# A change to a kernel

A Trainium2 kernel in Tile. Each change is traced through the code before it is run; then its result is given, and at the end why.

## The inputs

From the reference program:

~~~python
D_MODEL = 1024
BATCH = 1
SEQ = 512
DEPTH = 2
DEC_BATCH = 8
DEC_SEQ = 8
PAST_LEN = 4096
PAGE_SIZE = 128
N_POOL_LAYERS = (DEPTH + 1) // 2
N_GDN_LAYERS = DEPTH // 2
POOL_WINDOWS = (2, 4, 8, 16)
N_POOL_GROUPS = len(POOL_WINDOWS)
POOL_GROUP_DIM = D_MODEL // N_POOL_GROUPS
POOL_BUF = max(POOL_WINDOWS) - 1
GDN_K_HEADS = 8
GDN_V_HEADS = 16
GDN_HEAD_K = 128
GDN_HEAD_V = 128
GDN_QK_DIM = GDN_K_HEADS * GDN_HEAD_K
GDN_V_DIM = GDN_V_HEADS * GDN_HEAD_V
GDN_CONV_DIM = 2 * GDN_QK_DIM + GDN_V_DIM
GDN_IN_DIM = GDN_CONV_DIM + GDN_V_DIM + 2 * GDN_V_HEADS
CONV_WIDTH = 4
CHUNK = 64
D_FF = -(-8 * D_MODEL // (3 * 256)) * 256
EPS = 1e-6
kernel_name = 'hybrid_pool_gdn_decoder_step'
_drawn_inputs = setup_inputs
def setup_inputs(seed: int = 0) -> dict:
    key = jax.random.key(seed)
    ks = jax.random.split(key, 20)
    f32 = jnp.float32
    nrm = lambda k, s: jax.random.normal(k, s, f32)
    dt = jnp.exp(jax.random.uniform(ks[13], (N_GDN_LAYERS, GDN_V_HEADS), f32,
                                    jnp.log(0.001), jnp.log(0.1)))
    return {
        'x_prompt': nrm(ks[0], (BATCH, SEQ, D_MODEL)),
        'x_sample': nrm(ks[1], (DEC_BATCH, DEC_SEQ, D_MODEL)),
        'state_pool': nrm(ks[2], (N_POOL_LAYERS, DEC_BATCH, POOL_BUF, D_MODEL)),
        'state_gdn_conv': nrm(ks[3], (N_GDN_LAYERS, DEC_BATCH, CONV_WIDTH - 1, GDN_CONV_DIM)),
        'state_gdn_rec': 0.1 * nrm(ks[4], (N_GDN_LAYERS, DEC_BATCH, GDN_V_HEADS, GDN_HEAD_K, GDN_HEAD_V)),
        'norm_mix_pre': 1.0 + 0.05 * nrm(ks[5], (DEPTH, D_MODEL)),
        'norm_mix_post': 1.0 + 0.05 * nrm(ks[6], (DEPTH, D_MODEL)),
        'norm_ffn_pre': 1.0 + 0.05 * nrm(ks[7], (DEPTH, D_MODEL)),
        'norm_ffn_post': 1.0 + 0.05 * nrm(ks[8], (DEPTH, D_MODEL)),
        'pool_w': nrm(ks[9], (N_POOL_LAYERS, N_POOL_GROUPS, POOL_GROUP_DIM, POOL_GROUP_DIM)) * POOL_GROUP_DIM ** -0.5,
        'pool_scale': 1.0 + 0.1 * nrm(ks[10], (N_POOL_LAYERS, D_MODEL)),
        'gdn_w_in': nrm(ks[11], (N_GDN_LAYERS, D_MODEL, GDN_IN_DIM)) * D_MODEL ** -0.5,
        'gdn_conv_w': nrm(ks[12], (N_GDN_LAYERS, CONV_WIDTH, GDN_CONV_DIM)) * CONV_WIDTH ** -0.5,
        'gdn_a_log': jnp.log(jax.random.uniform(ks[14], (N_GDN_LAYERS, GDN_V_HEADS), f32, 1.0, 16.0)),
        'gdn_dt_bias': dt + jnp.log(-jnp.expm1(-dt)),
        'gdn_o_norm': 1.0 + 0.05 * nrm(ks[15], (N_GDN_LAYERS, GDN_HEAD_V)),
        'gdn_w_out': nrm(ks[16], (N_GDN_LAYERS, GDN_V_DIM, D_MODEL)) * GDN_V_DIM ** -0.5,
        'ffn_w_in': nrm(ks[17], (DEPTH, D_MODEL, 2 * D_FF)) * D_MODEL ** -0.5,
        'ffn_w_out': nrm(ks[18], (DEPTH, D_FF, D_MODEL)) * D_FF ** -0.5,
    }
def setup_inputs(seed=0):
    import zlib
    import numpy as np
    out = dict(_drawn_inputs(seed))
    spreads = {}
    factors = {}
    for name, (base, spread) in spreads.items():
        noise = np.random.default_rng([zlib.crc32(name.encode()), seed]).standard_normal(out[name].shape)
        drawn = base * np.exp(spread * noise) if base else spread * noise
        out[name] = __import__('jax').numpy.asarray(drawn.astype(out[name].dtype))
    for name, factor in factors.items():
        out[name] = (out[name] * factor).astype(out[name].dtype)
    return out
~~~

## The kernel

This version passes the check below. Parts that the changes do not touch are left out, as marked.

~~~python
import collections
import heapq
import random
from contextlib import ExitStack
import concourse.bass as bass
import concourse.tile as tile
from concourse import mybir
from concourse.masks import make_identity
from concourse._compat import with_exitstack
F32 = mybir.dt.float32
F32R = mybir.dt.float32r
I32 = mybir.dt.int32
# ... lines 13 to 17 left out
P = 128
D = 1024
NC = D // P
# ... lines 21 to 23 left out
SMP = NB * NT
T = SEQ + SMP
Half = collections.namedtuple("Half", "i o n")
HALVES = (Half(0, 0, 256), Half(1, 256, 320))
EVEN = (Half(0, 0, 288), Half(1, 288, 288))
EV = 288
KQ = NC // 2
# ... lines 31 to 37 left out
KH = 8
VH = 16
# ... lines 40 to 42 left out
SPANS = SEQ // P
SP1 = SPANS + 1
# ... lines 45 to 51 left out
class Plan:
    LAT = {"PE": 55.0, "ACT": 36.0, "DVE": 36.0, "POOL": 70.0, "SP": 60.0}
    ENGINES = ("PE", "ACT", "DVE", "POOL", "SP")
# ... lines 55 to 66 left out
        self.gone, self.ends, self.home, self.after = set(), set(), {}, {}
# ... lines 68 to 94 left out
    def region(ap):
# ... lines 96 to 98 left out
        if ap.space == DRAM:
            lo = ap.offset
            hi = lo + sum(s * (c - 1) for s, c in dims) + 1
            return lo, hi, 1
# ... lines 103 to 123 left out
    @staticmethod
    def rows(ap):
        n = list(ap.ap)[0][1]
        return 32 if n <= 32 else 64 if n <= 64 else 128
    def cost(self, eng, method, out, ins, k):
        n = self.size(out)
# ... lines 130 to 136 stand in the diff
            if ins[0].dtype != F32:
                t = 0.4375 * n + 6.5
            elif method == "transpose":
                t = max(n / 1.2 + 2, 62.0)
            else:
                t = 2 * (n / 1.2 + 4.5)
# ... lines 143 to 147 left out
        if eng == "ACT":
            extra = 93 * sum(self.is_ap(k.get(w)) for w in ("scale", "bias")) + (100 if "accum_out" in k else 0)
            t = 0.833 * max(n, 16) + (170 if ps else 205) + extra
            return t - 102, t
        if eng == "POOL":
            if method in ("memset", "tensor_copy"):
                t = 0.85 * n + (100 if method == "memset" else 183)
            elif method == "affine_select":
# ... lines 156 to 172 left out
    def put(self, method, calls, a, k):
# ... lines 174 to 180 left out
        for x in ins + outs:
            if x.space == PSUM:
                self.holds.setdefault(x.tensor.name, set()).add(i)
# ... lines 184 to 231 left out
    def finish(self):
# ... lines 233 to 240 left out
        for i in range(n - 1, -1, -1):
            e = ops[i][7]
            hold, done = ops[i][1][e]
# ... lines 244 to 275 left out
    def backward(self, order, times):
        ops, succ = self.ops, self.succ
        n = len(ops)
        eng, start, span, hold, then = [None] * n, [0.0] * n, [0.0] * n, [0.0] * n, {}
        for (i, e), (t, end) in zip(reversed(order), reversed(times)):
# ... lines 281 to 297 left out
        for _ in range(n):
# ... lines 299 to 304 left out
            for j in ops[i][4]:
                if eng[j] == e == "PE":
                    by = hold[j]
                else:
                    by = self.LAT[e] + (ops[j][1]["SP"][1] if eng[j] == "SP" else span[j])
# ... lines 310 to 314 left out
    def forward(self, rank):
# ... lines 316 to 322 left out
        mode, dma = {}, 0.0
# ... lines 324 to 375 left out
        while todo:
# ... lines 377 to 399 left out
            if e == "POOL":
# ... lines 401 to 410 left out
            elif e == "DVE" and port["POOL"] > t + 300:
# ... lines 412 to 416 left out
            hold, done = ops[i][1][e]
            m = ops[i][5]
            if m and m != mode.get(e):
                if e in mode:
                    change = self.TURN[e][abs(m - mode[e]) > 500]
                    hold, done = hold + change, done + change
                mode[e] = m
            if e == "PE":
                note(t, ops[i][6])
                done += hold * (fast - 1)
                hold *= fast
            taken[i] = True
            todo -= 1
            if e == "DVE" and ops[i][8] or e == "POOL" and ops[i][9] != "memset":
                other = port["POOL" if e == "DVE" else "DVE"]
                late = max(other - 130.0 - t, 0.0)
                hold, done = hold + late, done + late
                if e == "DVE" or ops[i][9] == "tensor_tensor":
                    port[e] = t + done
# ... lines 436 to 443 stand in the diff
                still[name] -= 1
                quiet[name] = max(quiet.get(name, 0.0), end)
            for j in succ[i]:
                at = t + hold if ops[j][7] == e == "PE" else end + self.LAT[ops[j][7]]
                when[j] = max(when[j], at)
# ... lines 449 to 473 left out
):
    nc = tc.nc
    plan = Plan(tc)
    PE, ACT, DVE, POOL, SP = (plan.engine(**{name: real}) for name, real in (
        ("PE", nc.tensor), ("ACT", nc.scalar), ("DVE", nc.vector), ("POOL", nc.gpsimd), ("SP", nc.sync)))
    EITHER = plan.engine(DVE=nc.vector, POOL=nc.gpsimd)
    mult, add, sub = ALU.mult, ALU.add, ALU.subtract
    def pool(name, bufs=1, space=None, stack=ctx):
        kw = {} if space is None else {"space": space}
        return stack.enter_context(tc.tile_pool(name=name, bufs=bufs, **kw))
    cst = pool("cst")
    hp = pool("hp")
    dp = pool("dp", space=DRAM)
    epsd = cst.tile([P, 2], F32, name="epsd")
    POOL.memset(epsd[:, 0:1], EPS)
    POOL.memset(epsd[:, 1:2], P * EPS)
    eps_c = epsd[:, 0:1]
    epsq_c = epsd[:, 1:2]
    warm = cst.tile([P, 1], F32, name="warm")
    ACT.activation(warm, eps_c, AF.Sqrt)
    ident = cst.tile([P, P], F32, name="ident")
    make_identity(nc, ident)
    ones = cst.tile([P, P], F32, name="ones")
    POOL.memset(ones, 1.0)
    t_le = cst.tile([P, P], F32, name="t_le")
    POOL.affine_select(t_le, ones, [[1, P]], ALU.is_ge, 0.0, base=0, channel_multiplier=-1)
    rcnt = cst.tile([P, 16], F32, name="rcnt")
    for t in range(16):
        POOL.memset(rcnt[:, t:t + 1], 1.0 / (t + 1))
    plan.start()
    plan.idle = ones
    seqm2 = cst.tile([P, NB], F32, name="seqm2")
    for h in range(2):
        sm = seqm2[h * SMP:(h + 1) * SMP]
        POOL.affine_select(sm, ones[:SMP, :NB], [[-NT, NB]], ALU.is_ge, 0.0, base=0, channel_multiplier=1)
        POOL.affine_select(sm, sm, [[NT, NB]], ALU.is_ge, 0.0, base=NT - 1, channel_multiplier=-1)
    seqm = seqm2[:SMP]
    prm = cst.tile([P, 73], F32, name="prm")
    cwt = cst.tile([P, P], F32, name="cwt")
# ... lines 513 to 519 left out
    og_d = dp.tile([VH, P, T], F32, name="og_d")
    z_d = dp.tile([VH, P, T], F32, name="z_d")
    gc_d = dp.tile([VH, SEQ], F32, name="gc_d")
    y_d = [dp.tile([NC, P, h.n], F32, name="y_d%d" % h.o) for h in HALVES]
    sp = pool("gsmp")
    bet = sp.tile([P, SP1, VH], F32, name="bet")
    gH = sp.tile([SMP, VH], F32R, name="gH")
    gL = sp.tile([SMP, VH], F32R, name="gL")
    ngs = sp.tile([P, SPANS, VH], F32, name="ngs")
    gce = sp.tile([P, SP1, VH], F32, name="gce")
# ... lines 530 to 535 stand in the diff
    nk = sp.tile([P, SP1, KH], F32, name="nk")
    psp = pool("psum", space=PSUM)
    RING = {"A": (0, 1, 2), "B": (3, 4, 5), "n0": (6,), "n1": (7,),
            "s": (0, 1, 2), "m": (3, 4), "k": (6, 5), "x": (7,), "e": (0, 1, 2, 5), "g": (6,)}
    turns = dict.fromkeys(RING, 0)
    def bank(tag, shape=(P, 512)):
        i = RING[tag][turns[tag] % len(RING[tag])]
        turns[tag] += 1
        idle = psp.tile([P, 512], F32, name="ps_w", tag="b%d" % i, bufs=1)
        t = psp.tile(list(shape), F32, name="ps_" + tag, tag="b%d" % i, bufs=1)
        plan.bank(i, idle, t)
        return t
# ... lines 548 to 555 stand in the diff
        DVE.tensor_tensor(s_le.rearrange("p (b t) -> p b t", b=NB),
                          t_le[:SMP, :SMP].rearrange("p (b t) -> p b t", b=NB),
                          seqm.unsqueeze(2).to_broadcast([SMP, NB, NT]), op=mult)
        DVE.tensor_tensor(s_gt.rearrange("p (b t) -> p b t", b=NB),
                          t_gt[:SMP, :SMP].rearrange("p (b t) -> p b t", b=NB),
                          seqm.unsqueeze(2).to_broadcast([SMP, NB, NT]), op=mult)
        DVE.tensor_copy(s_le2[:, SMP:], s_le)
        DVE.tensor_copy(s_gt2[:, SMP:], s_gt)
        s_gt_r = cst.tile([SMP, P], F32R, name="s_gt_r")
        DVE.tensor_copy(s_gt_r, s_gt2)
        s_in = cst.tile([P, SMP], F32, name="s_in")
        for h in range(2):
            q = slice(h * SMP, (h + 1) * SMP)
            DVE.tensor_tensor(s_in[q].rearrange("p (b t) -> p b t", b=NB), t_le[q, q].rearrange("p (b t) -> p b t", b=NB),
                              seqm2[q].unsqueeze(2).to_broadcast([SMP, NB, NT]), op=mult)
        s_st = cst.tile([P, SMP], F32, name="s_st")
        for h in range(2):
            q = slice(h * SMP, (h + 1) * SMP)
            DVE.tensor_tensor(s_st[q], s_in[q], ident[q, q], op=sub)
        eye2 = cst.tile([P, 32, 16], F32, name="eye2")
        par = cst.tile([P, 1], F32, name="par")
        for q in range(4):
            POOL.affine_select(par[32 * q:32 * q + 32], ones[:32, 0:1], [[0, 1]], ALU.is_ge, 0.0,
                               base=-16, channel_multiplier=1)
        eyo = tmp.tile([P, 32, 16], F32, name="eyo", tag="nacc1", bufs=1)
        POOL.memset(eye2, 0.0)
        POOL.memset(eyo, 0.0)
        POOL.affine_select(eye2, eye2, [[1, 32], [-2, 16]], ALU.not_equal, 1.0, base=0, channel_multiplier=0)
# ... lines 584 to 590 stand in the diff
        def __init__(self, stack, raw, bufs):
            self.p = pool("wp", stack=stack)
            self.raw, self.bufs = raw, bufs
        def load(self, src, row, col, nk, n=P, eng=EITHER):
            raw = self.p.tile([P, 8, P], F32, name="wraw", tag="wraw", bufs=self.raw)[:, :nk, :n]
            SP.dma_start(raw, src[row:row + nk * P, col:col + n].rearrange("(k p) m -> p k m", p=P))
            return self.split(raw, eng)
        def split(self, raw, eng=EITHER):
            _, nk, n = raw.shape
            h = self.p.tile([P, 8, P], F32R, name="wh", tag="wh", bufs=self.bufs)[:, :nk, :n]
            l = self.p.tile([P, 8, P], F32R, name="wl", tag="wl", bufs=self.bufs)[:, :nk, :n]
            ACT.activation(h, raw, AF.Copy)
            eng.tensor_tensor(l, raw, h.bitcast(F32), op=sub)
            return h, l
    def mm3(ps, w, acts, nk, first=True, last=True):
        wh, wl = w
        for k in range(nk):
# ... lines 608 to 610 left out
            PE.matmul(ps, wl[:, k], ah, start=False, stop=last and k == nk - 1)
    def h_of(hf):
        return lambda k: h_at(k, hf.o, hf.n)
    def split2(src, hi, lo):
        ACT.activation(hi, src, AF.Copy)
        EITHER.tensor_tensor(lo, src, hi.bitcast(F32), op=sub)
    def halftile(tp, what, hf, bufs, shape=None):
        return tp.tile(list(shape or (P, hf.n)), F32, name=what, tag="%s%d" % (what, hf.i), bufs=bufs)
    def add_sq(tp, acc, src, c, hf):
        if c == 0:
            acc.append(halftile(tp, "nacc", hf, 1))
            ACT.activation(acc[0], src, AF.Square)
        else:
            sq = halftile(tp, "nsq", hf, 2)
# ... lines 625 to 627 left out
            else:
                EITHER.tensor_tensor(acc[0], acc[0], sq, op=add)
    def rsqrt(y, v, t):
        DVE.tensor_scalar(y.bitcast(I32), v.bitcast(I32), -0.5, MAGIC, op0=mult, op1=add)
        for _ in range(3):
            DVE.scalar_tensor_tensor(out=t, in0=y, scalar=-0.5, in1=v, op0=mult, op1=mult)
            DVE.tensor_tensor(t, t, y, op=mult)
            DVE.scalar_tensor_tensor(out=y, in0=t, scalar=1.5, in1=y, op0=add, op1=mult)
    def rstd(tp, acc, hf, on_dve=False):
# ... lines 637 to 642 left out
        rc = halftile(tp, "nrc", hf, 1, (P, 4))[:, :len(offs)]
        if on_dve:
            v, t = (halftile(tp, w, hf, 1, (P, 4))[:, :len(offs)] for w in ("nv", "nt"))
            DVE.tensor_scalar(v, ps[:, :len(offs)], 1.0 / D, EPS, op0=mult, op1=add)
            rsqrt(rc, v, t)
        else:
            ACT.activation(rc, ps[:, :len(offs)], AF.Sqrt, bias=eps_c, scale=1.0 / D)
            DVE.reciprocal(rc, rc)
        dg = halftile(tp, "ndg", hf, 1)
        DVE.tensor_tensor(dg[:, :256].rearrange("p (i t) -> p i t", i=2), ident.unsqueeze(1).to_broadcast([P, 2, P]),
                          rc[:, :2].unsqueeze(2).to_broadcast([P, 2, P]), op=mult)
# ... lines 654 to 658 left out
    def post_norm(tp, x, m, acc, hf, gpost, acc2, on_dve=False):
        r = rstd(tp, acc, hf, on_dve)
        for c in range(NC):
# ... lines 662 to 665 left out
            EITHER.tensor_tensor(xc, xc, mc, op=add)
            if acc2 is not None:
                add_sq(tp, acc2, xc, c, hf)
    def pre_norm(tp, x, acc, hf, gpre, on_dve=False, keep=None):
        r = rstd(tp, acc, hf, on_dve)
# ... lines 671 to 680 left out
    class Strassen:
# ... lines 682 to 700 left out
        def load(self, src, cols):
# ... lines 702 to 706 left out
            lo, up = slice(0, KQ), slice(KQ, NC)
# ... lines 708 to 749 left out
    def ffn(layer, x, y, wts, xp, ap_, tp, head, finish, beside=None, turn=None):
# ... lines 751 to 818 left out
    with ExitStack() as s0:
# ... lines 820 to 822 left out
        tp = pool("tp0", stack=s0)
        with ExitStack() as st:
# ... lines 825 to 859 left out
            for g in (3, 2, 1, 0):
# ... lines 861 to 868 left out
                POOL.affine_select(t_, t_, [[POOL_BUF, NB], [0, NT]], ALU.is_ge, 0.0, base=POOL_BUF - 1,
                                   channel_multiplier=-1)
                POOL.affine_select(t_, t_, [[-POOL_BUF, NB], [-1, NT]], ALU.is_gt, 0.0, base=win - POOL_BUF,
                                   channel_multiplier=1)
# ... lines 873 to 888 left out
            def residual(tt, hi):
                n = P if tt < SPANS else SMP
                for c4 in range(0, NC, 4):
# ... lines 892 to 894 left out
                    ACT.activation(x[:, c4:c4 + 4, tt * P:tt * P + n], px[:, :, :n], AF.Copy)
# ... lines 896 to 902 left out
            for hf in HALVES:
# ... lines 904 to 906 left out
                for tt in mine:
                    tokens(tt)
                    residual(tt, hi)
                    if hi == 0 and tt == 0:
                        ps = bank("n0")
                        PE.transpose(ps[:, :73], prow, ident[:73, :73])
                        ACT.activation(prm, ps[:, :73], AF.Copy)
                if hi == 0:
# ... lines 915 to 921 left out
                    ACT.activation(cwt, ps[:, :P], AF.Copy)
                    load_x(3)
                    grow = ip.tile([P, D], F32, name="grow")
                    SP.dma_start(grow, norm_mix_pre[0:1, :].to_broadcast([P, D]))
# ... lines 926 to 930 left out
                for gi, g in enumerate((3, 2, 1, 0)):
                    dH = ip.tile([P, 2, n], F32R, name="dH", tag="dH", bufs=2)
                    dL = ip.tile([P, 2, n], F32R, name="dL", tag="dL", bufs=2)
                    for j in range(2):
# ... lines 935 to 943 left out
                        ACT.activation(dH[:, j, :256], ps[:, :256], AF.Copy, scale=gn)
                        DVE.scalar_tensor_tensor(out=dL[:, j, :256], in0=ps[:, :256], scalar=gn,
                                                 in1=dH[:, j, :256].bitcast(F32), op0=mult, op1=sub)
                        if hi == 1:
                            PE.matmul(ps[:, 256:n], xns[SPANS][:, cs], bs[g], start=True, stop=False)
                            PE.matmul(ps[:, 256:n], stp[:, cs], bt[g], start=False, stop=True)
                            ACT.activation(dH[:, j, 256:], ps[:, 256:n], AF.Copy)
                            DVE.tensor_tensor(dL[:, j, 256:], ps[:, 256:n], dH[:, j, 256:].bitcast(F32), op=sub)
                    wh, wl = pw[g // 2 * 2]
                    for m in range(2):
# ... lines 954 to 958 left out
                        ACT.activation(yc, ps, AF.Copy, scale=prm[:, G_PS + c:G_PS + c + 1])
                        add_sq(tp, acc, yc, 2 * gi + m, hf)
                post_pre(tp, x, y, acc, hf, G_MPOST, G_FPRE)
                SP.dma_start(x_m[:, :, o0:o0 + n], x[:, :, o0:o0 + n])
            POOL.tensor_tensor(grow[96:], xns[SPANS - 1][96:], grow[96:], op=mult)
            SP.dma_start(np_prompt[0, 0], grow[P - POOL_BUF:])
        plan.close("ip")
        with ExitStack() as st:
            ap_ = pool("ffn_act", stack=st)
            back = []
            def finish0(hf, acc):
                if not back:
                    back.append(xp.tile([P, NC, T], F32, name="xb", tag="x", bufs=1))
                    for h in EVEN:
                        SP.dma_start(back[0][:, :, h.o:h.o + h.n], x_m[:, :, h.o:h.o + h.n])
                at = slice(hf.o, hf.o + hf.n)
                acc2 = []
# ... lines 976 to 982 stand in the diff
    w_in = gdn_w_in[0]
    def inv32(ap_, W):
        A = ap_.tile([P, 32, 32], F32, name="ia", tag="ia", bufs=1)
        XT = ap_.tile([P, 2, 512], F32, name="ii", tag="ii", bufs=1)
        X = XT[:, 0].rearrange("p (j i) -> p j i", j=32)
        for b in range(4):
            s = slice(32 * b, 32 * b + 32)
            DVE.transpose(A[s], W[s, :, 32 * b:32 * b + 32].rearrange("p h i -> p i h").unsqueeze(2)
                          .to_broadcast([32, 32, 2, 16]))
            yield 1.2
        EITHER.tensor_copy(X, eye2)
        for m in range(31, 0, -1):
            lo = m // 2
            tv = XT[:, 1, :m * (16 - lo)].rearrange("p (j i) -> p j i", j=m)
            DVE.tensor_tensor(tv, A[:, m, :m].unsqueeze(2).to_broadcast([P, m, 16 - lo]),
                              X[:, m:m + 1, lo:].to_broadcast([P, m, 16 - lo]), op=mult)
            DVE.tensor_tensor(X[:, :m, lo:], X[:, :m, lo:], tv, op=sub)
            yield 2 * (m * (16 - lo) + 60) / 700
# ... lines 1001 to 1005 left out
    with ExitStack() as st:
# ... lines 1007 to 1009 left out
        def gates():
# ... lines 1011 to 1019 left out
            row = piece(2, VH)
            SP.dma_start(row[:, 0], gdn_a_log.to_broadcast([P, VH]))
            SP.dma_start(row[:, 1], gdn_dt_bias.to_broadcast([P, VH]))
            wab = wts.load(w_in, 0, CONV + VDIM, NC, 2 * VH)
            abt = cp_.tile([2 * VH, T], F32, name="abt", tag="ia", bufs=1)
            for hf in HALVES:
                _, o0, n = hf
                ps = bank("g")[:2 * VH, :n]
                mm3(ps, wab, h_of(hf), NC)
                ACT.activation(abt[:, o0:o0 + n], ps, AF.Copy)
            ps = bank("g")[:, :SP1 * 2 * VH].rearrange("p (t m) -> p t m", t=SP1)
            for tt in range(SPANS):
                PE.transpose(ps[:, tt], abt[:, tt * P:(tt + 1) * P], ident[:2 * VH, :2 * VH])
            PE.transpose(ps[:SMP, SPANS], abt[:, SEQ:], ident[:2 * VH, :2 * VH])
            PE.matmul(ps[SMP:, SPANS], abt[:, SEQ:], ident[:2 * VH, :2 * VH], start=True, stop=True)
            ab = piece(SP1, 2 * VH)
            ACT.activation(ab, ps, AF.Copy)
            ACT.activation(bet, ab[:, :, :VH], AF.Sigmoid)
            ea = piece(VH)
            ACT.activation(ea, row[:, 0], AF.Exp)
            xx = piece(SP1, VH)
            DVE.tensor_tensor(xx, ab[:, :, VH:], row[:, 1].unsqueeze(1).to_broadcast([P, SP1, VH]), op=add)
            e1 = piece(SP1, VH)
# ... lines 1043 to 1045 left out
            DVE.scalar_tensor_tensor(out=e1, in0=xx, scalar=0.0, in1=e1, op0=ALU.max, op1=add)
            g = piece(SP1, VH)
            DVE.scalar_tensor_tensor(out=g, in0=e1, scalar=-1.0, in1=ea.unsqueeze(1).to_broadcast([P, SP1, VH]),
                                     op0=mult, op1=mult)
            DVE.tensor_copy(gH, g[:SMP, SPANS])
            DVE.tensor_tensor(gL, g[:SMP, SPANS], gH.bitcast(F32), op=sub)
            ps = bank("g")[:VH, :SEQ]
            for s in range(SPANS):
                PE.matmul(ps[:, s * P:(s + 1) * P], g[:, s], t_le, start=True, stop=True)
            gcr = cp_.tile([VH, SEQ], F32, name="gcr", tag="T01", bufs=1)
            ACT.activation(gcr, ps, AF.Copy)
            SP.dma_start(gc_d, gcr)
            gx = cp_.tile([SMP, NB, VH], F32, name="gx", tag="rs", bufs=2)
            DVE.tensor_tensor(gx, g[:SMP, SPANS:SP1].to_broadcast([SMP, NB, VH]),
                              seqm.unsqueeze(2).to_broadcast([SMP, NB, VH]), op=mult)
            for dst, mp, ms in ((gce, t_le, s_le2), (kde, t_gt, s_gt2)):
                ps = bank("g")[:, :SP1 * VH].rearrange("p (t m) -> p t m", t=SP1)
                PE.matmul(ps[:, :SPANS], mp, g[:, :SPANS], start=True, stop=True)
                PE.matmul(ps[:, SPANS], ms, g[:SMP, SPANS], start=True, stop=True)
                if dst is gce:
                    ACT.activation(ngs, ps[:, :SPANS], AF.Copy, scale=-1.0)
                ACT.activation(dst, ps, AF.Exp)
            ps = bank("g")[:, :(SPANS + NB) * VH].rearrange("p (t m) -> p t m", m=VH)
# ... lines 1069 to 1080 left out
        def project(G, out, zh=()):
# ... lines 1082 to 1086 left out
            vs = gp.tile([P, 4, P], F32, name="vs", tag="vs", bufs=2)
            kt = gp.tile([P, SPANS, 2, P], F32, name="kt", tag="kt", bufs=2)
            out.append((qk, vt, qks, vs, kt))
# ... lines 1090 to 1105 left out
            ACT.activation(cst_t.rearrange("p c b r -> p c (b r)"), cp, AF.Copy)
# ... lines 1107 to 1115 left out
            def finish(j, kind, i, u, dst, dss):
                if kind == "k":
                    pv = bank("x", (P, SPANS, P))
                    for s in range(SPANS):
                        PE.transpose(pv[:, s], dst[:, s * P:(s + 1) * P], ident)
                    ACT.activation(kt[:, :, i], pv, AF.Copy)
# ... lines 1122 to 1124 left out
                elif kind == "q":
                    pv = bank("x", (P, SPANS, P))
                    for s in range(SPANS):
                        PE.transpose(pv[:, s], dst[:, s * P:(s + 1) * P], ident)
                    for s in range(SPANS):
                        ACT.activation(u[:, s * P:(s + 1) * P], pv[:, s], AF.Square, accum_out=ksq[:, s, 2 + i:3 + i])
                    if j == 3:
# ... lines 1132 to 1134 left out
                        hh = slice(2 * G, 2 * G + 2)
                        rn = pp.tile([P, SP1, 4], F32, name="rn", tag="rn", bufs=1)
                        vt_ = pp.tile([P, 2, SP1, 4], F32, name="rv", tag="rv", bufs=1)
                        DVE.tensor_scalar(vt_[:, 0, :SPANS], ksq, EPS, None, op0=add)
                        DVE.tensor_scalar(vt_[:, 0, SPANS], pst, EPS, None, op0=add)
                        rsqrt(rn, vt_[:, 0], vt_[:, 1])
                        DVE.tensor_tensor(nk[:, :, hh], rn[:, :, 0:2], vt_[:, 0, :, 0:2], op=mult)
                        DVE.tensor_scalar(rq[:, :, hh], rn[:, :, 2:4], float(P) ** -0.5, None, op0=mult)
                        DVE.tensor_tensor(rn[:, :, 0:2], rn[:, :, 0:2], rn[:, :, 0:2], op=mult)
                        for c in range(2):
# ... lines 1145 to 1150 stand in the diff
                    kh = 2 * G + i // 2
                    pv = bank("x", (P, SPANS, P))
                    for s in range(SPANS):
                        PE.transpose(pv[:, s], dst[:, s * P:(s + 1) * P], ident)
# ... lines 1155 to 1161 stand in the diff
                psA, psB = both
                if len(pend) == 2:
                    finish(*pend.pop(0))
                u = pp.tile([P, SP1 * P], F32, name="u", tag="u", bufs=UB)
                us = u[:, UW:UTOT].rearrange("p (b s) -> p b s", b=NB)
                POOL.memset(u[:, :CW - 1], 0.0)
                EITHER.tensor_copy(us[:, :, :CW - 1], cst_t[:, j])
                ACT.activation(u[:, CW - 1:CW - 1 + 256], psA, AF.Copy)
                ACT.activation(u[:, CW - 1 + 256:UW], psB[:, :256], AF.Copy)
                ACT.activation(us[:, :, CW - 1:], psB[:, 256:].rearrange("p (b t) -> p b t", b=NB), AF.Copy)
                EITHER.tensor_copy(nct[:, j, :CW - 1], u[:, SEQ:UW])
                EITHER.tensor_copy(nct[:, j, CW - 1:].rearrange("p (b r) -> p b r", b=NB), us[:, :, NT:])
                nn = UTOT - (CW - 1)
                ac = pp.tile([P, UTOT], F32, name="ac", tag="ac", bufs=ACB)
                ACT.activation(ac[:, :nn], u[:, :nn], AF.Copy, scale=cwt[:, cc:cc + 1])
                for w in range(1, CW):
                    DVE.scalar_tensor_tensor(out=ac[:, :nn], in0=u[:, w:w + nn],
                                             scalar=cwt[:, w * 32 + cc:w * 32 + cc + 1], in1=ac[:, :nn],
                                             op0=mult, op1=add)
# ... lines 1181 to 1188 left out
                if kind != "v":
                    EITHER.tensor_tensor(sqs[:, j].rearrange("p (x t) -> p x t", x=2), dup(dss), dup(dss), op=mult)
# ... lines 1191 to 1196 left out
            for j4 in range(2):
# ... lines 1198 to 1201 left out
                ACT.activation(nco, pn_, AF.Copy)
# ... lines 1203 to 1225 left out
        POOL.memset(BD, 0.0)
        kx = cp_.tile([P, NB * (P + NT)], F32, name="kx")
        POOL.memset(kx, 0.0)
        E2 = [slice(0, SMP), slice(SMP, P)]
        def sample_front(G, qks, Ts, Qs, ks):
            de = cp_.tile([P, 2, 2, SMP], F32, name="des", tag="sn", bufs=1)
# ... lines 1232 to 1234 left out
            for i, src in enumerate((gH, gL)):
                gt = gts[:, i]
                EITHER.tensor_tensor(gt, s_le.unsqueeze(1).to_broadcast([SMP, 4, SMP]),
                                   src[:, h4].bitcast(F32).unsqueeze(2).to_broadcast([SMP, 4, SMP]), op=mult)
                PE.matmul(ps, s_gt_r, gt, start=i == 0, stop=i == 1)
            for e, q in enumerate(E2):
                ACT.activation(de[q, 0], ps[q].rearrange("p (d e) i -> p d e i", e=2)[:, :, e], AF.Exp)
            DVE.tensor_tensor(de[:, 1], de[:, 0], s_st.unsqueeze(1).to_broadcast([P, 2, SMP]), op=mult)
            DVE.tensor_tensor(de[:, 0], de[:, 0], s_in.unsqueeze(1).to_broadcast([P, 2, SMP]), op=mult)
            yield 0.6
            for hd in range(2):
                pk = bank("k")
                pkv = pk[:, :P].rearrange("p (x i) -> p x i", x=2)
                pt = pk[:, P:2 * P]
# ... lines 1249 to 1251 left out
                for e, q in enumerate(E2):
                    h = 4 * G + 2 * hd + e
                    DVE.scalar_tensor_tensor(out=BD[q, hd, q], in0=pkv[q, 0], scalar=bet[q, SPANS, h:h + 1],
                                             in1=de[q, 1, hd], op0=mult, op1=mult)
                    DVE.tensor_tensor(Qs[:, hd, e], pkv[q, 1], de[q, 0, hd], op=mult)
                ACT.activation(ks[:, hd], pt, AF.Copy)
                DVE.tensor_tensor(ks[E2[1], hd], pt[E2[1]], ks[E2[1], hd].bitcast(F32), op=sub)
                yield 0.8
            sn = cp_.tile([P, 4, 2, P], F32, name="sn", tag="sn", bufs=1)
            BT, M2T, R, V = (sn[:, i] for i in range(4))
# ... lines 1262 to 1267 left out
            ACT.activation(BT, pb[:, :2], AF.Copy)
# ... lines 1269 to 1272 left out
            ACT.activation(M2T, pb[:, 2:], AF.Copy)
            DVE.tensor_tensor(R, pb[:, :2], ident.unsqueeze(1).to_broadcast([P, 2, P]), op=add)
# ... lines 1275 to 1277 left out
            ACT.activation(V, pb[:, :2], AF.Copy)
# ... lines 1279 to 1281 left out
            DVE.tensor_tensor(R, R, pb[:, :2], op=add)
# ... lines 1283 to 1285 left out
            for e, q in enumerate(E2):
                for c in E2:
                    DVE.tensor_tensor(Ts[:, :, e, c], R[q, :, q], pb[q, :2, q], op=sub)
            yield 0.5
        def sample_heads(G, qks, vs, Ts, Qs, ks, oss):
            lo, up = E2
            for hd in range(2):
                kh = 2 * G + hd
                h2 = slice(2 * kh, 2 * kh + 2)
                S0 = []
                for b4, tag in ((0, "ia"), (4, "ii")):
                    s_ = cp_.tile([P, 4, 2, P], F32, name="St", tag=tag, bufs=1)
                    for e in range(2):
                        SP.dma_start(s_[:, :, e], state_gdn_rec[0, b4:b4 + 4, 2 * kh + e].rearrange("b k v -> k b v"))
                    S0.append(s_)
                for x_ in range(2):
                    EITHER.tensor_copy(kx.rearrange("p (b w) -> p b w", b=NB)[:, :, x_ * SMP:x_ * SMP + NT],
                                    qks[:, hd, x_].rearrange("p (b t) -> p b t", b=NB))
                km = cp_.tile([P, NB, P], F32R, name="km", tag="T01", bufs=1)
                EITHER.tensor_tensor(km, ks[:, hd:hd + 1].bitcast(F32).to_broadcast([P, NB, P]),
                                   seqm2.unsqueeze(2).to_broadcast([P, NB, P]), op=mult)
                pk = bank("k", (P, 2, 2 * P))
                for i in range(4):
                    for j in range(4):
                        b, q = 4 * (j % 2) + i, slice(32 * j, 32 * j + 32)
                        PE.matmul(pk[q, 0], kx[:, b * P + 32 * j:b * P + 32 * j + 32], S0[b // 4][:, b % 4],
                                  start=i == 0, stop=i == 3, tile_position=(0, 32 * j))
                for i in range(2):
# ... lines 1314 to 1336 stand in the diff
                    PE.matmul(po[up, 0, e * P:(e + 1) * P], Qs[:, hd, e], vn[up, e], start=True, stop=True,
                              tile_position=(SMP, SMP))
                o = vs[up, 2 * hd:2 * hd + 2]
                DVE.scalar_tensor_tensor(out=o, in0=po[up, 0].rearrange("p (e v) -> p e v", e=2),
                                         scalar=rq[up, SPANS, kh:kh + 1], in1=t1, op0=mult, op1=add)
                for e in range(2):
                    jk = cp_.tile([P, P], F32, name="jk", tag="Rs", bufs=1)[up]
                    ACT.activation(jk, o[:, e], AF.Square, accum_out=oss[up, SPANS, 2 * hd + e:2 * hd + e + 1])
                yield 0.6
                for b in range(0, NB, 2):
                    pS = bank("s", (P, 2, 2, P))
                    for bb in range(2):
                        PE.matmul(pS[:, bb], km[:, b + bb], vH, start=True, stop=False)
                        PE.matmul(pS[:, bb], km[:, b + bb], vL, start=False, stop=True)
                    sv = S0[b // 4][:, b % 4:b % 4 + 2]
                    DVE.tensor_tensor(sv, sv, pS, op=add)
                    if b % 4 == 2:
                        for e in range(2):
                            SP.dma_start(nr_sample[0, b - 2:b + 2, 2 * kh + e].rearrange("b k v -> k b v"),
                                              S0[b // 4][:, :, e])
                    yield 0.5
        def scan(G, qk, vt, QD, kt, Uv, oss):
            S = [None, None]
            for s in range(SPANS):
                sl = slice(s * P, (s + 1) * P)
                st8 = {}
                for hd in range(2):
                    vv = vt[:, s, 2 * hd:2 * hd + 2]
                    hh = slice(4 * G + 2 * hd, 4 * G + 2 * hd + 2)
                    rs = vv
                    t1 = None
                    if s > 0:
                        pk = bank("k", (P, 2, 2 * P))
                        PE.matmul(pk[:, 0], qk[:, hd, 0, sl], S[hd], start=True, stop=True)
                        PE.matmul(pk[:, 1], qk[:, hd, 1, sl], S[hd], start=True, stop=True)
                        rs = cp_.tile([P, 2, P], F32, name="rs", tag="rs", bufs=2)
                        for e in range(2):
                            h = 4 * G + 2 * hd + e
# ... lines 1375 to 1382 stand in the diff
                    vv, rs, t1, hh = st8[hd]
                    pv = bank("s", (P, 2, 2 * P))
                    for e in range(2):
                        PE.matmul(pv[:, 0, e * P:(e + 1) * P], Uv[:, 2 * hd + e, s], rs[:, e], start=True, stop=True)
                    vn = cp_.tile([P, 2, P], F32, name="vn", tag="vn", bufs=2)
# ... lines 1388 to 1394 stand in the diff
                    vv, vn, ve, t1, hh = st8[hd]
                    ps = bank("s")[:, :2 * P]
                    PE.matmul(ps, kt[:, s, hd], ve, start=True, stop=True)
                    Sn = cp_.tile([P, 2, P], F32, name="S%d" % hd, tag="S%d" % hd, bufs=2)
                    for e in range(2):
                        h = 4 * G + 2 * hd + e
                        if s == 0:
                            ACT.activation(Sn[:, e], ps[:, e * P:(e + 1) * P], AF.Copy)
                        else:
                            DVE.scalar_tensor_tensor(out=Sn[:, e], in0=S[hd][:, e], scalar=glp[:, s, h:h + 1],
                                                     in1=ps[:, e * P:(e + 1) * P], op0=mult, op1=add)
                    S[hd] = Sn
                    yield 1.0
                for hd in range(2):
                    vv, vn, ve, t1, hh = st8[hd]
                    po = bank("s", (P, 2, 2 * P))
                    for e in range(2):
                        PE.matmul(po[:, 0, e * P:(e + 1) * P], QD[:, 2 * hd + e, s], vn[:, e], start=True, stop=True)
# ... lines 1413 to 1419 stand in the diff
                        jk = cp_.tile([P, P], F32, name="jk", tag="Rs", bufs=1)
                        ACT.activation(jk, vv[:, e], AF.Square, accum_out=oss[:, s, 2 * hd + e:2 * hd + e + 1])
                    yield 0.6
            for hd in range(2):
                SP.dma_start(nr_prompt[0, 0, 4 * G + 2 * hd:4 * G + 2 * hd + 2].rearrange("h k v -> k h v"), S[hd])
        def core(G, pr_, out):
            qk, vt, qks, vs, kt = pr_
            QD = cp_.tile([P, 4, SPANS, P], F32, name="QD", tag="QD", bufs=1)
            oss = cp_.tile([P, SP1, 4], F32, name="oss", tag="oss", bufs=2)
            POOL.memset(oss[:, SPANS], 1.0)
            out.append(oss)
            TQ = cp_.tile([P, 2, 2, P], F32, name="TQ", tag="TQ", bufs=1)
            Ts, Qs = TQ[:SMP], TQ[SMP:, :, :, :SMP]
            ks = cp_.tile([P, 2, P], F32R, name="ks", tag="ks", bufs=1)
            Uv = Uw.rearrange("p (h s) i -> p h s i", h=4)
            h4 = slice(4 * G, 4 * G + 4)
# ... lines 1436 to 1444 stand in the diff
                for hd in range(2):
                    pk = bank("k")
                    pkv = pk[:, :2 * P].rearrange("p (x i) -> p x i", x=2)
                    PE.matmul(pkv, qk[:, hd, 0, sl], qk[:, hd, :, sl], start=True, stop=True)
                    for e in range(2):
                        h = 2 * hd + e
                        DVE.scalar_tensor_tensor(out=Uv[:, h, s], in0=pkv[:, 0],
                                                 scalar=bet[:, s, 4 * G + h:4 * G + h + 1], in1=de[:, h],
                                                 op0=mult, op1=mult)
                    DVE.tensor_tensor(QD[:, 2 * hd:2 * hd + 2, s], pkv[:, 1:2].to_broadcast([P, 2, P]),
                                      de[:, 2 * hd:2 * hd + 2], op=mult)
# ... lines 1456 to 1462 left out
            for t in (T01, Rs, R2[:64]):
                POOL.memset(t, 0.0)
# ... lines 1465 to 1471 left out
            def out_of(pr, to, j, c, scale=1.0):
                for i in range(2):
                    q = 64 * i + 32 * j
                    ACT.activation(to(slice(8 * i, 8 * i + 8)), pr[q:q + 32, :, c], AF.Copy, scale=scale)
            lo, up = slice(0, 32), slice(32, 64)
            for b, c in ((0, lo), (2, up)):
# ... lines 1478 to 1480 left out
            for u in range(16):
                for i, c in enumerate((lo, up)):
                    PE.matmul(pr[E[i], u], Uw[:, u, E[i]], T01[:, u, c], start=True, stop=True, tile_position=(0, 64 * i))
            ACT.activation(Rs[Q[1], :, lo], pr[Q[1]], AF.Copy)
            ACT.activation(Rs[Q[3], :, up], pr[Q[3]], AF.Copy)
            DVE.transpose(T01[Q[1], :, up], Uw[Q[1], :, Q[1]])
            POOL.memset(T01[Q[2], :, up], 0.0)
            pu, pt = bank("s", (P, 8, 64)), bank("s", (P, 8, 64))
            products(pt, lambda un: Uw[:, un, :64], lambda un: Rs[:, un, lo], 32)
            products(pu, lambda un: Rs[:, un], odd)
            out_of(pt, lambda us: T01[Q[1], us, lo], 1, lo, -1.0)
            out_of(pu, lambda us: Uw[Q[0], us, Q[1]], 0, lo, -1.0)
            out_of(pu, lambda us: Uw[Q[2], us, Q[3]], 1, up, -1.0)
            pr = bank("k", (P, 8, 64))
            products(pr, lambda un: Uw[:, un, 64:], lambda un: T01[:, un])
            for i in range(2):
                ACT.activation(R2[64:, 8 * i:8 * i + 8], pr[E[i]], AF.Copy)
            pu = bank("s", (P, 8, 64))
            products(pu, lambda un: R2[:, un], lambda un: Uw[:, un, 64:])
            for i in range(2):
                ACT.activation(Uw[:64, 8 * i:8 * i + 8, 64:], pu[E[i]], AF.Copy, scale=-1.0)
            yield from braid(scan(G, qk, vt, QD, kt, Uv, oss), sample_heads(G, qks, vs, Ts, Qs, ks, oss), 2)
        def gate_norm(pr_, oss):
            up = E2[1]
            ACT.activation(oss, oss, AF.Sqrt, bias=eps_c, scale=1.0 / P)
            DVE.reciprocal(oss, oss)
            o = pr_[3][up]
            DVE.tensor_tensor(o, o, oss[up, SPANS].unsqueeze(2).to_broadcast([SMP, 4, P]), op=mult)
        def gate(G, h, pr_, oss, zz=None):
            vt = pr_[1]
            EITHER.tensor_tensor(vt[:, :, h], vt[:, :, h],
                                             oss[:, :SPANS, h:h + 1].to_broadcast([P, SPANS, P]), op=mult)
# ... lines 1513 to 1522 left out
        def gate_s(pr_, zss):
            up = E2[1]
# ... lines 1525 to 1541 left out
        def load_o(c, h, his=(0, 1)):
            og = pp.tile([P, SP1 * P], F32, name="og", tag="u", bufs=UB)[:, :T]
            lo, up = HALVES[his[0]].o, sum(HALVES[his[-1]][1:])
# ... lines 1545 to 1616 left out
    tp = pool("tp1", stack=s2)
# ... lines 1618 to 1716 left out
~~~

## The check

Each version is built for the chip and then run in the instruction-level simulator with its race detector on. The run must end, and the outputs must be finite and agree with the reference within bounds. A version can fail by a data race, a semaphore race, a deadlock, NaN or inf, wrong values, a read of memory that it has not written, or a refusal by the build. The simulator fills memory that was never written with NaN and refuses most reads of bytes that still belong to an earlier tile. Tile gives a tile its slot at its first write; tiles of one tag take their slots in the order in which the code first writes them, while other ready work may be reordered; a deadlock over slots is found when the kernel is built.

## Change 1, to the kernel above

~~~diff
--- before.py
+++ after.py
@@ -130,7 +130,7 @@
         if method == "dma_start":
             m = n * list(out.ap)[0][1]
             hold = 2500.0 if out.space == DRAM and ins[0].space == DRAM else 400.0 if m > 16384 else 350.0
-            return hold, 2000.0 + m * 4 / 240.0
+            return hold, 2700.0 + m * 4 / 240.0
         ps = any(x.space == PSUM for x in ins)
         if eng == "PE":
             rows = self.rows(ins[0])
@@ -436,8 +436,8 @@
             free[e] = t + hold
             end = t + done
             if e == "SP":
-                dma = max(dma, t + 1400) + (done - 2000)
-                end = dma + 600
+                dma = max(dma, t + 1400) + (done - 2700)
+                end = dma + 1300
             order.append((i, e))
             times.append((t, end))
             for name in ops[i][10]:
@@ -530,6 +530,7 @@
     gcq = sp.tile([P, SP1, VH], F32, name="gcq")
     ngc = sp.tile([P, SP1, VH], F32, name="ngc")
     kde = sp.tile([P, SP1, VH], F32, name="kde")
+    bk = sp.tile([P, SP1, VH], F32, name="bk")
     gls = sp.tile([P, NB, VH], F32, name="gls")
     glp = sp.tile([P, SPANS, VH], F32, name="glp")
     rq = sp.tile([P, SP1, KH], F32, name="rq")
@@ -548,8 +549,6 @@
     def masks(tmp):
         t_gt = cst.tile([P, P], F32, name="t_gt")
         POOL.affine_select(t_gt, ones, [[-1, P]], ALU.is_gt, 0.0, base=0, channel_multiplier=1)
-        bar = cst.tile([P, P], F32, name="bar")
-        DVE.tensor_scalar(bar, t_gt, -1e30, None, op0=mult)
         s_le2 = cst.tile([SMP, P], F32, name="s_le2")
         s_gt2 = cst.tile([SMP, P], F32, name="s_gt2")
         s_le, s_gt = s_le2[:, :SMP], s_gt2[:, :SMP]
@@ -584,7 +583,7 @@
         POOL.affine_select(eyo, eyo, [[1, 32], [-2, 16]], ALU.not_equal, 1.0, base=-1, channel_multiplier=0)
         DVE.tensor_tensor(eyo, eyo, eye2, op=sub)
         DVE.scalar_tensor_tensor(out=eye2, in0=eyo, scalar=par, in1=eye2, op0=mult, op1=add)
-        return t_gt, bar, s_le2, s_gt2, s_gt_r, s_in, s_st, eye2
+        return t_gt, s_le2, s_gt2, s_gt_r, s_in, s_st, eye2
     def dup(ap):
         return ap.unsqueeze(1).to_broadcast([ap.shape[0], 2, ap.shape[1]])
     class Weights:
@@ -976,7 +975,7 @@
                 post_norm(tp, back[0], y, acc, hf, G_FPOST, acc2)
                 SP.dma_start(x_d[:, :, at], back[0][:, :, at])
                 pre_norm(tp, back[0], acc2, hf, G_MPRE + NC)
-            t_gt, bar, s_le2, s_gt2, s_gt_r, s_in, s_st, eye2 = masks(tp)
+            t_gt, s_le2, s_gt2, s_gt_r, s_in, s_st, eye2 = masks(tp)
             s_le = s_le2[:, :SMP]
             ffn(0, x, y, wts, xp, ap_, tp, 6, finish0)
     plan.close("xp0", "tp0", "ffn_act")
@@ -1145,6 +1144,7 @@
                             h2 = slice(4 * G + 2 * c, 4 * G + 2 * c + 2)
                             DVE.tensor_tensor(bet[:, :, h2], bet[:, :, h2], rn[:, :, c:c + 1].to_broadcast([P, SP1, 2]),
                                               op=mult)
+                            DVE.tensor_tensor(bk[:, :, h2], bet[:, :, h2], kde[:, :, h2], op=mult)
                             DVE.tensor_tensor(gcq[:, :, h2], gce[:, :, h2],
                                               rq[:, :, 2 * G + c:2 * G + c + 1].to_broadcast([P, SP1, 2]), op=mult)
                 else:
@@ -1155,7 +1155,7 @@
                     DVE.tensor_tensor(vt[:, :, i], pv, nk[:, :SPANS, kh:kh + 1].to_broadcast([P, SPANS, P]), op=mult)
                     pv = bank("x")[:SMP, :P]
                     PE.transpose(pv, dss, ident)
-                    DVE.tensor_scalar(vs[:SMP, i], pv, nk[:SMP, SPANS, kh:kh + 1], None, op0=mult)
+                    ACT.activation(vs[:SMP, i], pv, AF.Copy, scale=nk[:SMP, SPANS, kh:kh + 1])
             for j, (kind, i, cc) in enumerate(chunks):
                 both = early[j:j + 1]
                 yield from halves(wts.load(w_in, 0, cc * P, NC), both)
@@ -1314,23 +1314,28 @@
                     EITHER.tensor_tensor(S0[i], S0[i], gls[:, 4 * i:4 * i + 4, h2].unsqueeze(3).to_broadcast([P, 4, 2, P]),
                                        op=mult)
                 sn = cp_.tile([P, 4, 2, P], F32, name="sn", tag="sn", bufs=1)
-                rs, t1, vn, ve = sn[lo, 0], sn[up, 1], sn[:, 2], sn[:, 3]
+                rs, t1, vn = sn[lo, 0], sn[up, 1], sn[:, 2]
                 for e in range(2):
                     h = 2 * kh + e
                     DVE.scalar_tensor_tensor(out=rs[:, e], in0=pk[lo, 0, e * P:(e + 1) * P],
                                              scalar=ngc[lo, SPANS, h:h + 1], in1=vs[lo, 2 * hd + e], op0=mult, op1=add)
-                DVE.tensor_tensor(t1, pk[up, 0].rearrange("p (e v) -> p e v", e=2),
-                                  gcq[up, SPANS, h2].unsqueeze(2).to_broadcast([SMP, 2, P]), op=mult)
+                for e in range(2):
+                    ACT.activation(t1[:, e], pk[up, 0, e * P:(e + 1) * P], AF.Copy,
+                                   scale=gcq[up, SPANS, 2 * kh + e:2 * kh + e + 1])
                 yield 3.5
                 pv = bank("s", (P, 2, 2 * P))
                 for e in range(2):
                     PE.matmul(pv[:, 0, e * P:(e + 1) * P], Ts[:, hd, e], rs[:, e], start=True, stop=True)
                 DVE.tensor_tensor(vn, pv[:, 0].rearrange("p (e v) -> p e v", e=2),
                                   bet[:, SPANS, h2].unsqueeze(2).to_broadcast([P, 2, P]), op=mult)
-                EITHER.tensor_tensor(ve, vn, kde[:, SPANS, h2].unsqueeze(2).to_broadcast([P, 2, P]), op=mult)
                 vH = cp_.tile([P, 2, P], F32R, name="vH", tag="vH", bufs=1)
                 vL = cp_.tile([P, 2, P], F32R, name="vL", tag="vL", bufs=1)
-                split2(ve, vH, vL)
+                for e in range(2):
+                    by = bk[:, SPANS, 2 * kh + e:2 * kh + e + 1]
+                    ve = pv[:, 0, e * P:(e + 1) * P]
+                    ACT.activation(vH[:, e], ve, AF.Copy, scale=by)
+                    DVE.scalar_tensor_tensor(out=vL[:, e], in0=ve, scalar=by, in1=vH[:, e].bitcast(F32),
+                                             op0=mult, op1=sub)
                 yield 0.6
                 po = bank("s", (P, 2, 2 * P))
                 for e in range(2):
@@ -1375,8 +1380,9 @@
                             DVE.scalar_tensor_tensor(out=rs[:, e], in0=pk[:, 0, e * P:(e + 1) * P],
                                                      scalar=ngc[:, s, h:h + 1], in1=vv[:, e], op0=mult, op1=add)
                         t1 = cp_.tile([P, 2, P], F32, name="t1", tag="t1", bufs=2)
-                        DVE.tensor_tensor(t1, pk[:, 1].rearrange("p (e v) -> p e v", e=2),
-                                          gcq[:, s, hh].unsqueeze(2).to_broadcast([P, 2, P]), op=mult)
+                        for e in range(2):
+                            ACT.activation(t1[:, e], pk[:, 1, e * P:(e + 1) * P], AF.Copy,
+                                           scale=gcq[:, s, hh.start + e:hh.start + e + 1])
                         yield 1.2
                     st8[hd] = (vv, rs, t1, hh)
                 for hd in range(2):
@@ -1388,7 +1394,9 @@
                     DVE.tensor_tensor(vn, pv[:, 0].rearrange("p (e v) -> p e v", e=2),
                                       bet[:, s, hh].unsqueeze(2).to_broadcast([P, 2, P]), op=mult)
                     ve = cp_.tile([P, 2, P], F32, name="ve", tag="ve", bufs=2)
-                    EITHER.tensor_tensor(ve, vn, kde[:, s, hh].unsqueeze(2).to_broadcast([P, 2, P]), op=mult)
+                    for e in range(2):
+                        ACT.activation(ve[:, e], pv[:, 0, e * P:(e + 1) * P], AF.Copy,
+                                       scale=bk[:, s, hh.start + e:hh.start + e + 1])
                     yield 1.2
                     st8[hd] = (vv, vn, ve, t1, hh)
                 for hd in range(2):
@@ -1413,7 +1421,7 @@
                     pov = po[:, 0].rearrange("p (e v) -> p e v", e=2)
                     rqc = rq[:, s, 2 * G + hd:2 * G + hd + 1]
                     if t1 is None:
-                        DVE.tensor_scalar(vv, pov, rqc, None, op0=mult)
+                        ACT.activation(vv, pov, AF.Copy, scale=rqc)
                     else:
                         DVE.scalar_tensor_tensor(out=vv, in0=pov, scalar=rqc, in1=t1, op0=mult, op1=add)
                     for e in range(2):
@@ -1436,9 +1444,9 @@
             for s in range(SPANS):
                 de = QD[:, :, s]
                 SP.dma_start(de, gc_d[h4, s * P:(s + 1) * P].unsqueeze(0).to_broadcast([P, 4, P]))
-                EITHER.tensor_tensor(de, de, bar.unsqueeze(1).to_broadcast([P, 4, P]), op=add)
                 for h in range(4):
                     ACT.activation(de[:, h], de[:, h], AF.Exp, bias=ngs[:, s, 4 * G + h:4 * G + h + 1])
+                POOL.affine_select(de, de, [[0, 4], [1, P]], ALU.is_ge, 0.0, base=0, channel_multiplier=-1)
             for s in range(SPANS):
                 sl = slice(s * P, (s + 1) * P)
                 de = QD[:, :, s]
~~~

### Trace

1. The diff, in order.
 - `cost`: SP `done` goes from 2000 to 2700 base. `forward`: the same constant is subtracted, and `end = dma + 1300`.
 - New `bk` [P, 5, 16] F32 in pool `gsmp`.
 - `bar` [P, P] F32 leaves `cst`, along with its place in the return and in the unpacking.
 - `finish`, kind "q", j == 3: `bk = bet * kde` for each head pair.
 - `finish`, kind "v": `vs[:SMP, i]` is written by ACT, not DVE.
 - `sample_heads`: `t1` on ACT per e; `ve` in `sn[:, 3]` goes; `vH`, `vL` come straight from `pv` scaled by `bk`.
 - `scan`: `t1` on ACT per e; `ve` on ACT from `pv` scaled by `bk`; the `t1 is None` output on ACT.
 - `core`: the add of `bar` before Exp goes; `POOL.affine_select` to 0 comes after Exp.

2. Cost model. `return hold, 2700.0 + m * 4 / 240.0` pairs with `(done - 2700)`, so the transfer part stays m*4/240. These numbers choose an order. The data dependencies come from `succ` and from Tile's own tracking, so no data dependency is altered. The lines that keep bank order in the plan are partly left out. `plan.bank(i, idle, t)` and `self.holds` still register every PSUM operand of every call, on any engine.

3. Space. `bk` adds 5*16*4 = 320 bytes per partition and `bar` frees 128*4 = 512. The net is 192 bytes less. No printed line other than the removed ones reads `bar`.

4. `bk` before its first read. `gates` writes `bet` by Sigmoid, then `gce` and `kde` in one loop: `for dst, mp, ms in ((gce, t_le, s_le2), (kde, t_gt, s_gt2))`. All five columns are covered: `ps[:, :SPANS]` from `mp`, and `ps[:, SPANS]` from `ms` [64, 128], which gives 128 rows. The passing line `DVE.tensor_tensor(gcq[:, :, h2], gce[:, :, h2], ...)` already needs `gates` to be traced before j == 3. Since `kde` is written in that same `gates` loop, it is ready as well. For G = 0, c = 0 the slice h2 is 0:2; for G = 3, c = 1 it is 14:16. All 16 heads are filled over the four groups, each before its own scan.

5. Value of `bk`. Just before it, `bet` is multiplied by `rn`, which by then is squared. Old: ve = (pv * bet) * kde with that updated `bet`. New: ve = pv * (bet * kde), with the same `bet`. Only rounding differs. In `scan`, `hh.start + e` is 4G + 2hd + e, which equals h. In `sample_heads`, `2 * kh + e` with kh = 2G + hd gives the same head. The indices agree.

6. Operand legality. The new ACT calls read PSUM fp32 and write SBUF with a [P, 1] F32 `scale`. The Trainium skill, "ScalarE: Activation LUTs", lets scale be a per-partition pointer, and `scale=cwt[:, cc:cc + 1]` is an existing instance of that form. `t1 = sn[up, 1]` is on partitions 64..127, as are `pk[up, 0]` and `gcq[up, ...]`. `vs[:SMP, i]`, `pv` [64, 128] and `nk[:SMP, ...]` are on 0..63. `vL` is one `scalar_tensor_tensor` with one PSUM tensor, one SBUF tensor and one pointer scalar; this matches the form of the `dL` line. `vH` is F32R written by Copy with a scale, as `dH` is.

7. Could ACT and DVE meet in one PSUM bank? In `scan`, DVE writes `vn` from `pv` and ACT writes `ve` from `pv`, the same tile and bank; ACT `t1` and DVE `rs` share `pk`. Both are tracked operands of one tensor, and Tile serialises same-bank accesses of two engines within a tensor. The suspicion closes there, and the next tile of the ring must wait for the release, which depends on every accessor.

8. Slots. `ve` in `scan` still takes tag "ve" with 2 buffers, first written by ACT. In `sample_heads`, `sn[:, 3]` is now neither written nor read: `rs` takes row 0, `t1` row 1, `vn` row 2. `vH` and `vL` keep one buffer each, and the later matmuls read both after both e writes. `split2` gave the same high and low parts over the same shape. No new cycle appears.

9. The select. `affine_select(de, de, [[0, 4], [1, P]], is_ge, 0.0, base=0, channel_multiplier=-1)` keeps i - p >= 0. The old mask came from `t_gt`, which is 1 for p - i > 0. The kept sets agree, the diagonal included, for all four heads. `de` is SBUF with shape [P, 4, P], legal for POOL. The later readers `Uv` and `QD` follow it through `de`.

10. What does Exp see now? Previously an entry with i < p was near -1e30 before `ACT.activation(de[:, h], de[:, h], AF.Exp, bias=ngs[...])`, giving 0. Now the argument there is gc[i] - gc[p]. `gc_d` comes from `PE.matmul(ps[:, s * P:(s + 1) * P], g[:, s], t_le)`, a running sum of g over a span of 128 tokens, and `ngs` is its negative. As g = -ea * softplus(xx) is below zero, the argument for i < p is positive. It is a sum of up to 127 terms of |g|.

11. Size of that sum. `gdn_a_log` is the log of a uniform draw from 1 to 16, so `ea` is in 1..16. `gdn_dt_bias` is the inverse softplus of dt, with dt log-uniform in 0.001..0.1. The projection column has weights of scale D^-0.5 on a normed input, so it is about a unit normal. For a small dt, softplus averages roughly dt * e^0.5 = 1.6 dt, a little less at dt = 0.1. With ea = 12 and dt = 0.06: 12 * 0.09 is about 1.1 per token, and 127 tokens give about 140. fp32 exp overflows past about 88.7. The threshold is about ea * dt > 0.43. For one head drawn at random, the chance is about an eighth (dt > 0.05 at ea = 8.5 has chance ln 2 / ln 100 = 0.15). Over 16 heads at least one is likely, near 0.9, and one corner p = 127, i = 0 is enough. A typical head, at 8.5 * 0.02 * 127 or about 22, stays finite.

12. Does the select make this harmless? If it chooses by index, the final `de` is 0 in those places and the products downstream are right. The inf still stands in `QD` between the ACT write and the POOL read, as the output of one instruction and the input of another. If fill were by multiplication, inf * 0 would give NaN. The exponentials into `gce` and `kde` do not have this trait: they are taken of sums of negative g. The sample path masks before its Exp too, through `s_le` and `s_gt_r`. Whether the simulator stops at an infinite intermediate is not printed; the Trainium skill does not say. It is the weak link of the finding.

13. Weighing. Schedule constants, `bk`, the moves to ACT, the mask geometry and the banks all close. The one open place is Exp on the unmasked triangle, where overflow depends on data but is probable for these draws and does not depend on schedule. A finiteness test on intermediates would be met there, before any output. The forecast is inf on the way; if only outputs are tested, the select by index would hide it and the version would pass.

Verdict before the run: it produces NaN or inf (chance of passing: 39 in 100).

### Result

The version produced NaN or inf.

~~~text
NonfiniteError: dt.float32@QD_1761_set+1536:[[2048, 128], [1, 128]]_acted has 271 nonfinite elements, 1.654052734375%
~~~

## Trying a fix

Steps 10 to 12 found it: Exp now sees the unmasked triangle. The message's QD slice is one head's `de[:, h]`, 128 by 128, as ACT wrote it; 271 of 16384 entries are 1.654 per cent. The mask has to act before Exp.

~~~diff
--- before.py
+++ after.py
@@ -1445,7 +1445,7 @@
                 de = QD[:, :, s]
                 SP.dma_start(de, gc_d[h4, s * P:(s + 1) * P].unsqueeze(0).to_broadcast([P, 4, P]))
+                POOL.affine_select(de, de, [[0, 4], [1, P]], ALU.is_ge, -1e30, base=0, channel_multiplier=-1)
                 for h in range(4):
                     ACT.activation(de[:, h], de[:, h], AF.Exp, bias=ngs[:, s, 4 * G + h:4 * G + h + 1])
-                POOL.affine_select(de, de, [[0, 4], [1, P]], ALU.is_ge, 0.0, base=0, channel_multiplier=-1)
             for s in range(SPANS):
                 sl = slice(s * P, (s + 1) * P)
~~~

The select keeps i >= p and fills the rest with -1e30, so Exp yields 0 there and at most about 1 elsewhere, as with `bar`. No tile or instruction is added, and `bar` stays gone. The order becomes DMA, POOL, ACT, all tracked through `de`. What remains is a fault that the early stop hid, in the later `bk` and ACT lines or in the replanned order; their indices and slots agree, so passing is likely. Chance of passing: 88 in 100.

The patched version passed the check.

The run confirms that with the mask before Exp the whole check passes, so no second fault showed behind the first; the patched version was not run on a chip. The patch cures the overflow at its source. It gives up one part of the change, the select placed after Exp, so Exp again waits for the mask. `bar` stays gone, and the other hunks pass together, none of them tested alone.

## Why change 1 failed

The deciding rule comes from the message: a non-finite result of an ACT activation fails the check even if a later instruction would overwrite it. Before the change, the add of `bar` put about -1e30 on the entries with i < p, so Exp gave 0 there.

On a chip, the later select likely replaces every inf by index before `Uv` or `QD` reads it, so likely only the checker objects. This was not run.

The trace in hindsight. The forecast was right. Steps 10 and 11 decided it: the unmasked triangle has positive exponents, and the given draws make an overflow probable. The result settles the doubt of step 12, "Whether the simulator stops at an infinite intermediate": it does. The pass of the patched version, which differs only in the place and fill of the select, bears this out.

One number in step 11 is false: "8.5 * 0.02 * 127 or about 22" drops the step's own factor of 1.6. With it the sum is about 35, still below 88.7, so the typical head stays finite as said. The threshold 0.43, the chance of about an eighth and the 0.9 over 16 heads recompute correctly.

Step 12 had no printed rule of the check for intermediates to rest on, and step 13 therefore left the outcome open. Step 2 leaned partly on left-out lines.

To carry over. When a change moves a causal mask from before an exponential to after it, bound the exponent on the masked side with the real input ranges: a later select does not stop a check that rejects a non-finite result of the exponential itself.
